# A change to a kernel

A Trainium2 kernel in Tile for eight cores. Each change is traced through the code before it is run; then its result is given, and at the end why.

## The inputs

From the reference program:

~~~python
D_MODEL = 1024
BATCH = 1
SEQ = 512
DEPTH = 1
CHUNK = 64
CONV_WIDTH = 512
CONV_KERNEL = 31
RWKV_WIDTH = 512
RWKV_HEAD = 64
RWKV_HEADS = RWKV_WIDTH // RWKV_HEAD
LORA_W = 64
LORA_A = 64
LORA_G = 128
N_EXPERTS = 64
TOP_K = 8
N_GROUPS = 8
TOPK_GROUPS = 4
D_EXPERT = 256
D_SHARED = 256
ROUTED_SCALE = 2.5
EXPERT_BLOCK = 256
RMS_EPS = 1e-6
LN_EPS = 1e-5
GN_EPS = 64e-5
COL_CONV = 2 * CONV_WIDTH
COL_RWKV = 3 * RWKV_WIDTH + LORA_W + LORA_A + LORA_G
COL_GATE = 2 * D_MODEL
D_IN = COL_CONV + COL_RWKV + COL_GATE
kernel_name = 'hybrid_conv_rwkv7_moe_stream_encoder'
_drawn_inputs = setup_float32
def setup_float32(seed: int = 0) -> dict:
    key = jax.random.key(0)
    keys = jax.random.split(key, 40)
    counter = [0]
    def nk():
        k = keys[counter[0]]
        counter[0] += 1
        return k
    def nrm(shape, scale):
        return jax.random.normal(nk(), shape, jnp.float32) * scale
    def gain(shape):
        return 1.0 + nrm(shape, 0.05)
    L, D, CW, RW = DEPTH, D_MODEL, CONV_WIDTH, RWKV_WIDTH
    return {
        'x': nrm((BATCH, SEQ, D), 1.0),
        'c': nrm((BATCH, D), 1.0),
        'w_ada': nrm((L, D, 6 * D), 0.5 * D ** -0.5),
        'b_ada': nrm((L, 6 * D), 0.02),
        'norm_mix_pre': gain((L, D)),
        'norm_mix_post': gain((L, D)),
        'norm_ffn_pre': gain((L, D)),
        'norm_ffn_post': gain((L, D)),
        'w_in': nrm((L, D, D_IN), D ** -0.5),
        'mu_shift': jax.random.uniform(nk(), (L, COL_RWKV), jnp.float32),
        'conv_w': nrm((L, CONV_KERNEL, CW), CONV_KERNEL ** -0.5),
        'conv_b': nrm((L, CW), 0.02),
        'conv_ln_g': gain((L, CW)),
        'conv_ln_b': nrm((L, CW), 0.02),
        'p_conv': nrm((L, CW, D), CW ** -0.5),
        'w0': nrm((L, RW), 1.0) - 1.5,
        'w2': nrm((L, LORA_W, RW), LORA_W ** -0.5),
        'a0': nrm((L, RW), 0.5),
        'a2': nrm((L, LORA_A, RW), 0.5 * LORA_A ** -0.5),
        'g2': nrm((L, LORA_G, RW), LORA_G ** -0.5),
        'k_k': 0.85 + nrm((L, RW), 0.05),
        'k_a': gain((L, RW)),
        'r_k': nrm((L, RWKV_HEADS, RWKV_HEAD), 0.1),
        'gn_g': gain((L, RW)),
        'gn_b': nrm((L, RW), 0.02),
        'p_rwkv': nrm((L, RW, D), RW ** -0.5),
        'w_o': nrm((L, D, D), D ** -0.5),
        'w_router': nrm((L, D, N_EXPERTS), D ** -0.5),
        'b_router': nrm((L, N_EXPERTS), 0.01),
        'we_gate': nrm((L, N_EXPERTS, D, D_EXPERT), D ** -0.5),
        'we_up': nrm((L, N_EXPERTS, D, D_EXPERT), D ** -0.5),
        'we_down': nrm((L, N_EXPERTS, D_EXPERT, D), D_EXPERT ** -0.5),
        'ws_gate': nrm((L, D, D_SHARED), D ** -0.5),
        'ws_up': nrm((L, D, D_SHARED), D ** -0.5),
        'ws_down': nrm((L, D_SHARED, D), D_SHARED ** -0.5),
    }
def setup_float32(seed=0):
    import zlib
    import numpy as np
    out = dict(_drawn_inputs(seed))
    spreads = {}
    factors = {'norm_ffn_post': 4.123, 'conv_b': 2.874, 'conv_ln_b': 3.646, 'k_k': 3.247, 'gn_b': 5.184}
    for name, (base, spread) in spreads.items():
        noise = np.random.default_rng([zlib.crc32(name.encode()), seed]).standard_normal(out[name].shape)
        drawn = base * np.exp(spread * noise) if base else spread * noise
        out[name] = __import__('jax').numpy.asarray(drawn.astype(out[name].dtype))
    for name, factor in factors.items():
        out[name] = (out[name] * factor).astype(out[name].dtype)
    return out
def setup_inputs():
    return {k: jnp.asarray(v).astype(jnp.bfloat16) for k, v in setup_float32(0).items()}
~~~

## The kernel

This version passes the check below. Parts that the changes do not touch are left out, as marked.

~~~python
from contextlib import ExitStack
import concourse.bass as bass
from concourse import mybir
from concourse.kernels.custom_comms import mesh
F32 = mybir.dt.float32
F32R = mybir.dt.float32r
F16 = mybir.dt.float16
I32 = mybir.dt.int32
U32 = mybir.dt.uint32
BF = mybir.dt.bfloat16
AF = mybir.ActivationFunctionType
OP = mybir.AluOpType
AX = mybir.AxisListType
GROUPS = [list(range(8))]
C8 = ("core_a", "core_b", "hbm")
SIZE = {F32: 4, F32R: 4, F16: 2, I32: 4, BF: 2}
def input_shard_spec():
    c2 = (None, C8)
    return {
        "w0": c2, "a0": c2, "k_k": c2, "k_a": c2, "gn_g": c2, "gn_b": c2, "conv_b": c2,
        "r_k": (None, C8, None),
        "w2": (None, None, C8), "a2": (None, None, C8), "g2": (None, None, C8),
        "conv_w": (None, None, C8),
    }
class Arena:
    def __init__(self, pool, base, cap):
        self.pool, self.free_list, self.used = pool, [(base, cap)], {}
    def __call__(self, shape, dt, name):
        n = SIZE[dt]
        for s in shape[1:]:
            n *= s
        n = (n + 31) // 32 * 32
        for i, (o, l) in enumerate(self.free_list):
            if l >= n:
                self.free_list[i:i + 1] = [(o + n, l - n)] if l > n else []
                self.used[name] = (o, n)
                return self.pool.tile(shape, dt, name=name, offset=o)
        raise ValueError(f"arena full at {name} ({n}): {self.free_list}")
    def free(self, *names):
        for nm in names:
            self.free_list.append(self.used.pop(nm))
        self.free_list.sort()
        out = []
        for o, l in self.free_list:
            if out and out[-1][0] + out[-1][1] == o:
                out[-1] = (out[-1][0], out[-1][1] + l)
            else:
                out.append((o, l))
        self.free_list = out
class Logged:
    def __init__(self, eng):
        self.eng, self.log = eng, {}
    def keep(self, name, inst):
        self.log.setdefault(name, []).append(inst)
        return inst
    def __getattr__(self, name):
        return getattr(self.eng, name)
def kernel(tc, ins, outs, dbg=None):
    nc = tc.nc
    out = outs[0]
    V, S, P, T = nc.vector, nc.scalar, nc.gpsimd, Logged(nc.tensor)
    K = T.keep
    pid = nc.partition_id()
    D = lambda name, ap: dbg(name, ap) if dbg else None
    L, H = slice(0, 64), slice(64, 128)
    def bc(ap, n, axis):
        a = ap.unsqueeze(axis)
        shp = list(a.shape)
        shp[axis] = n
        return a.broadcast_to(shp)
    with ExitStack() as es:
# ... lines 72 to 74 left out
        dp = es.enter_context(tc.tile_pool(name="dp", bufs=1, space=bass.MemoryType.DRAM))
        ZB = 32 * 1024
        Z = Arena(pool, 0, ZB)
        A = Arena(pool, ZB, 190 * 1024 - ZB)
        def after(inst, *others, sync=False):
            cl = mybir.DependencyClass.Sync if sync else mybir.DependencyClass.NoSync
            for o in others:
                tc.add_manual_dep(inst.ins, o.ins.name, mybir.DependencyInfo(cl, mybir.DependencyReason.DATA), reason="order")
        tab = {"load": None, "users": []}
        def table(name):
            i = S.preload_act_table_set(name)
            after(i, *tab["users"], *([tab["load"]] if tab["load"] else []))
            tab["load"], tab["users"] = i, []
            return i
        def act(out, in_, func, **kw):
            i = S.activation(out=out, in_=in_, func=func, **kw)
            if func in (AF.Ln, AF.Exp, AF.Silu, AF.Tanh):
                after(i, tab["load"])
                tab["users"].append(i)
            return i
        paced = []
        depth = [4]
        def ldp(out, in_):
            i = nc.sync.dma_start(out=out, in_=in_)
            if len(paced) >= depth[0]:
                after(i, paced[-depth[0]], sync=True)
            paced.append(i)
            return i
        def bank(name, dt=F32):
            return ps.tile([128, 512 if dt == F32 else 1024], dt, name=name, tag="b")
        def fbank(name, dt=F32):
            return pf.tile([128, 512 if dt == F32 else 1024], dt, name=name, tag="f")
        cb = A([128, 16], F32, "cb")
        cols = {}
        def const_col(v):
            if v not in cols:
                i = len(cols)
                V.memset(cb[:, i:i + 1], v)
                cols[v] = i
            return cb[:, cols[v]:cols[v] + 1]
        def cbc(v, n, sl=slice(0, 128)):
            return const_col(v)[sl].broadcast_to([sl.stop - sl.start, n])
        def rsq(o, src, scale, eps, sl=slice(0, 128)):
            i = act(o, src, AF.Ln, scale=scale, bias=const_col(eps)[sl])
            return i, act(o, o, AF.Exp, scale=-0.5)
# ... lines 120 to 208 left out
        def load_gu(e):
            if e not in wgu:
                wgu[e] = A([128, 8, 512], BF, f"wgu{e}")
            for i, nm in enumerate(("we_gate", "we_up")):
                wv = ins[nm][0, bass.ds(pid + 8 * e, 1)].rearrange("o (k p) n -> p (o k) n", p=128)
                for j in range(2):
                    ldp(out=wgu[e][:, 4 * j:4 * j + 4, i * 256:(i + 1) * 256], in_=wv[:, 4 * j:4 * j + 4])
# ... lines 216 to 261 left out
        def block16(src, t1, name):
            t0 = A([128, 128], F16, name + "a")
            P.affine_select(out=t0[:], in_=src[:], pattern=[[-16, 8], [0, 16]], compare_op=OP.is_ge, fill=0.0, base=0, channel_multiplier=1)
            P.affine_select(out=t1, in_=t0[:], pattern=[[16, 8], [0, 16]], compare_op=OP.is_ge, fill=0.0, base=15, channel_multiplier=-1)
            A.free(name + "a")
# ... lines 267 to 316 left out
        def adamm(w, n, bias, name, tiles=None):
            pm = fbank("pm" + name)
            for i in range(n):
                for k in range(8):
                    alast[0] = K("pm" + name, T.matmul(pm[:, 2 * i:2 * i + 2], w[:, k, i * 128:(i + 1) * 128], cs2[:, k, :], start=(k == 0), stop=(k == 7)))
            m, r = tiles or (A([128, n], F32, "mods" + name), A([128, 8, n], F32, "mod" + name))
            pmv = pm[:, 0:2 * n].rearrange("p (i two) -> p i two", two=2)
            V.tensor_add(out=m[:], in0=pmv[:, :, 0], in1=bias)
            V.tensor_add(out=m[:], in0=m[:], in1=pmv[:, :, 1])
            mesh.tile_mesh_allgather_device(tc, r[:], m[:], "R p f -> S p R f", replica_groups=GROUPS, stream="mod" + name)
            return r[:].rearrange("p r f -> p (r f)")
# ... lines 328 to 362 left out
        after(V.tensor_copy(out=vecC[:, 0:7], in_=pvc[:, 0:7]), hlast)
        after(V.tensor_copy(out=vecC[:, 27:29], in_=pvc[:, 7:9]), hlast)
        after(V.tensor_copy(out=vecB[:, 40:41], in_=pvc[:, 10:11]), hlast)
# ... lines 366 to 373 left out
        def zfull(c0, name, first=None):
            pb = fbank(name)
            for i, k in enumerate(korder):
                m = K(name, T.matmul(pb[:], win[:, k, c0:c0 + 128], hT[:, k, 1:513], start=(i == 0), stop=(i == 7)))
                if first:
                    after(m, first)
            return pb
        zlast = [None]
        def zhl(c0, name, first=None):
            pb = bank(name)
            for h in range(2):
                for i, k in enumerate(korder):
                    zlast[0] = T.matmul(pb[h * 64:(h + 1) * 64, 0:257], win[:, k, c0:c0 + 64], hT[:, k, h * 256:h * 256 + 257], start=(i == 0), stop=(i == 7))
                    if first:
                        after(zlast[0], first)
            return pb
        zg = A([128, 512], F32, "zg")
        def shift_full(pb):
            S.activation(out=zm2[:, 1:513], in_=pb[:], func=AF.Identity, scale=vecB[:, 40:41])
            V.scalar_tensor_tensor(out=zg[:], in0=pb[:], scalar=ommB[:], in1=zm2[:, 0:512], op0=OP.mult, op1=OP.add)
        def shift_hl(pb, i, name, dt=F32, behind=None):
            zm = A([128, 256], F32, "zm" + name)
            z = A([128, 256], dt, "z" + name)
            S.activation(out=zm[:], in_=pb[:, 0:256], func=AF.Identity, scale=vC(i))
            z_i = V.scalar_tensor_tensor(out=z[:], in0=pb[:, 1:257], scalar=ommC[:, i:i + 1], in1=zm[:], op0=OP.mult, op1=OP.add)
            if behind:
                after(z_i, behind)
            A.free("zm" + name)
            return z
        def E(name, dt=F32):
            return A([128, 256], dt, name)
        def c2(t):
            return t.rearrange("p (c t) -> p c t", c=2)
# ... lines 407 to 476 left out
        BG = E("BG")
        GG = E("GG")
# ... lines 479 to 496 left out
        def gram(pairs, name):
            pb = [bank(f"{name}{h}") for h in range(2)]
            for i, (l, r) in enumerate(pairs):
                for c in (0, 2, 1, 3):
                    o = i * 256 + (c % 2) * 128
                    gl = T.matmul(pb[c // 2][:, o:o + 128], l[hb(c), cs_(c)], r[hb(c), cs_(c)], start=True, stop=True)
            return pb, gl
        class M:
            def __init__(self, tiles, i):
                self.tiles, self.i = tiles, i
            def __call__(self, c):
                return self.tiles[c // 2][:, self.i, c % 2, :]
        evs = [None, None]
        def evac(h, o, i, scale=None):
            if h == 0:
                evs[h] = S.copy(out=o, in_=i) if scale is None else S.mul(out=o, in_=i, mul=scale)
            else:
                evs[h] = V.tensor_copy(out=o, in_=i) if scale is None else V.tensor_scalar_mul(out=o, in0=i, scalar1=scale)
        def masked(pb, i, mask, n, name):
            tiles = [A([128, n, 2, 128], F16, f"{name}{h}") for h in range(2)]
            for h in range(2):
                src = pb[h][:, i * 256:(i + n) * 256].rearrange("p (n c t) -> p n c t", n=n, c=2)
                V.tensor_mul(out=tiles[h][:], in0=src, in1=bc(mask, 2, 2))
            return [M(tiles, k) for k in range(n)]
        def stage(name, specs, scale=None):
            n = len(specs)
            tiles = [A([128, n, 2, 128], F16, f"{name}{h}") for h in range(2)]
            for h in range(2):
                pb = bank(f"p{name}{h}")
                for i, terms in enumerate(specs):
                    for c in (2 * h, 2 * h + 1):
                        o = (2 * i + c % 2) * 128
                        for t, (l, r) in enumerate(terms):
                            T.matmul(pb[:, o:o + 128], idh[:] if l is None else l(c), r(c), start=(t == 0), stop=(t == len(terms) - 1))
                evac(h, tiles[h][:].rearrange("p n c t -> p (n c t)"), pb[:, 0:n * 256], scale)
            return [M(tiles, k) for k in range(n)]
        def drop(*names):
            A.free(*[f"{n}{h}" for n in names for h in range(2)])
        pL, glast = gram([(At, Bt), (Bt, At)], "pL")
        L16, LT16 = masked(pL, 0, mA[:], 2, "X1")
        X2, X2T = stage("X2", [[(LT16, L16)], [(L16, LT16)]])
        TT0t = [A([128, 1, 2, 128], F16, f"TT0{h}") for h in range(2)]
        for h in range(2):
            P.tensor_sub(out=TT0t[h][:, 0], in0=bc(idh[:], 2, 1), in1=LT16.tiles[h][:, 1])
        TT0 = M(TT0t, 0)
        (Lo,) = masked(pL, 0, lo[:].unsqueeze(1), 1, "Lo")
        pMT, _ = gram([(Kt, At), (Bt, Rt)], "pMT")
        X4, X4T = stage("X4", [[(X2T, X2)], [(X2, X2T)]])
        (TT1,) = stage("TT1", [[(None, TT0), (X2, TT0)]])
        MT, PTn = masked(pMT, 0, mB[:], 2, "MB")
        drop("X1", "X2", "TT0")
        U = A([128, 4, 5, 64], F16, "U")
        for h in range(2):
            pt = bank(f"pt{h}")
            for c in (2 * h, 2 * h + 1):
                for i, (l, r) in enumerate(((At, dgm), (Bt, dgn), (Kt, dge), (zv, None))):
                    rr = id2r[hb(c), :] if r is None else r[hb(c), c % 2, :]
                    o = i * 128 + (c % 2) * 64
                    T.matmul(pt[:, o:o + 64], l[hb(c), cs_(c)], rr, start=True, stop=True)
            S.copy(out=U[:, 2 * h:2 * h + 2, 1:5], in_=pt[:].rearrange("p (i c f) -> p c i f", i=4, c=2))
        Btk = lambda c: U[:, c, 2, :]
        Ket = lambda c: U[:, c, 3, :]
        Vt = lambda c: U[:, c, 4, :]
        (X8,) = stage("X8", [[(X4T, X4)]])
        (TT2,) = stage("TT2", [[(None, TT1), (X4, TT1)]])
        pmv = bank("pmv")
        for c in range(4):
            T.matmul(pmv[:, c * 64:(c + 1) * 64], MT(c), Vt(c), start=True, stop=True)
        S.copy(out=U[:, :, 0, :], in_=pmv[:, 0:256].rearrange("p (c f) -> p c f", c=4))
        (TT3,) = stage("TT3", [[(None, TT2), (X8, TT2)]])
        drop("X4", "TT1", "X8", "TT2")
        pQT, _ = gram([(Kt, Rt)], "pQT")
        (QT,) = masked(pQT, 0, ui[:].unsqueeze(1), 1, "QT")
        VA = lambda c: U[:, c, 0:2, :].rearrange("p i f -> p (i f)")
        Nn, NTn = stage("N1", [[(TT3, Lo)], [(Lo, TT3)]], -1.0)
        (W0,) = stage("W0", [[(TT3, VA)]])
        drop("TT3", "Lo")
        N2, N2T = stage("N2", [[(NTn, Nn)], [(Nn, NTn)]])
        (W1_,) = stage("W1", [[(None, W0), (NTn, W0)]])
        drop("N1", "W0")
        N4T, W2 = stage("N4", [[(N2, N2T)], [(None, W1_), (N2T, W1_)]])
        drop("N2", "W1")
        (W3,) = stage("W3", [[(None, W2), (N4T, W2)]])
        drop("N4")
        TX = lambda c: W3(c)[:, 0:64]
        W1 = lambda c: W3(c)[:, 64:128]
        pH = bank("pH")
        T.matmul(pH[L, 0:64], Ket(0), Vt(0), start=True, stop=False)
        T.matmul(pH[L, 0:64], Btk(0), TX(0), start=False, stop=True)
        pG = bank("pG")
        G = A([128, 64], F16, "G")
        for c in (1, 2):
            K("pG", T.matmul(pG[hb(c), 0:64], W1(c), Btk(c), start=True, stop=True))
        Sh = A([128, 2, 64], F16, "Sh")
        V.tensor_copy(out=Sh[L, 1, :], in_=pH[L, 0:64])
        for c in (1, 2):
            V.scalar_tensor_tensor(out=G[hb(c), :], in0=id2[hb(c), :], scalar=dc[hb(c), c % 2:c % 2 + 1], in1=pG[hb(c), 0:64], op0=OP.mult, op1=OP.add)
        pS = [bank("pS2"), bank("pS3")]
        for c in (1, 2):
            o = pS[c - 1][H, 0:64]
            T.matmul(o, Ket(c), Vt(c), start=True, stop=False)
            T.matmul(o, Btk(c), TX(c), start=False, stop=False)
            K(f"pS{c}", T.matmul(o, G[hb(c), :], Sh[hb(c), c % 2, :], start=False, stop=True))
            V.tensor_copy(out=Sh[H, c - 1, :], in_=o)
        pRh = bank("pRh")
        for c in (1, 2, 3):
            K("pRh", T.matmul(pRh[hb(c), cs_(c)], W1(c), PTn(c), start=True, stop=True))
        Rh = E("Rh", F16)
        for c in (1, 2, 3):
            rh_i = V.scalar_tensor_tensor(out=Rh[hb(c), cs_(c)], in0=f(Rt)[hb(c), cs_(c)], scalar=em[hb(c), c % 2:c % 2 + 1], in1=pRh[hb(c), cs_(c)], op0=OP.mult, op1=OP.add)
        pY = bank("pY")
        for c in range(4):
            o = pY[hb(c), cs_(c)]
            T.matmul(o, Vt(c), QT(c), start=True, stop=False)
            T.matmul(o, TX(c), PTn(c), start=False, stop=(c == 0))
            if c:
                K("pY", T.matmul(o, Sh[hb(c), c % 2, :], Rh[hb(c), cs_(c)], start=False, stop=True))
        pcz = zfull(448, "pcz", rlast)
        act(ecv[:], pcz[64:128, :], AF.Tanh, scale=0.5)
        V.scalar_tensor_tensor(out=ub[0:64, 30:542], in0=ecv[:], scalar=1.0, in1=pcz[0:64, :], op0=OP.add, op1=OP.mult)
        S.copy(out=ub[64:128, 29:541], in_=ub[0:64, 30:542])
        pE = zfull(128, "pE", rlast)
        shift_full(pE)
        act(zg[:], zg[:], AF.Tanh, scale=0.5)
        V.tensor_scalar(out=sgh[:], in0=zg[:], scalar1=0.5, scalar2=0.5, op0=OP.mult, op1=OP.add)
        pg = fbank("pg")
        for h in range(2):
            T.matmul(pg[h * 64:(h + 1) * 64, 0:256], lg2[:], sgh[:, h * 256:(h + 1) * 256], start=True, stop=True)
        S.copy(out=gT[:], in_=pg[:, 0:256])
        pvb = fbank("pvb", BF)
        vlast = T.transpose(pvb[0:64, 0:20], stC[0:20, :], idb[0:20, 0:20])
        after(vlast, glast)
        T.transpose(pvb[64:128, 0:20], stC[0:20, :], idb[0:20, 0:20])
        after(T.transpose(pvb[:, 32:72], stB[0:40, :], idb[0:40, 0:40]), glast)
        after(V.tensor_copy(out=vecC[:, 7:27], in_=pvb[:, 0:20]), hlast)
        V.tensor_scalar_mul(out=vecC[:, 11:27], in0=vecC[:, 11:27], scalar1=0.5)
        after(V.tensor_copy(out=vecB[:, 0:40], in_=pvb[:, 32:72]), hlast)
        P.tensor_scalar_mul(out=hid2[:], in0=id2[:], scalar1=0.5)
        P.tensor_mul(out=cd[:], in0=bc(hid2[:], 16, 1), in1=bc(vecB[:, 24:40], 64, 2))
        pva2 = fbank("pva2", BF)
        K("pva2", T.transpose(pva2[:, 0:22], stA[0:22, :], idb[0:22, 0:22]))
        V.tensor_copy(out=vecA[:, 18:22], in_=pva2[:, 18:22])
        mod2 = adamm(ada2, 4, vecA[:, 18:22], "2", mods2)
        A.free("At", "Bt", "Kt", "zw", "twd", "za")
        st4 = A([128, 4], F32, "st4")
        xjunk = A([128, 512], BF, "xjunk")
        after(S.activation(out=xjunk[:], in_=xo[:], func=AF.Square, accum_out=st4[:, 3:4]), evs[0])
        A.free("xjunk")
        P.tensor_copy(out=wrf[:], in_=wr[:])
        pcv = fbank("pcv")
        for m in range(16):
            for h, sl in ((0, L), (1, H)):
                T.matmul(pcv[sl, 0:256], cd[:, m, :], ub[:, 2 * m + 256 * h:2 * m + 256 * h + 256], start=(m == 0), stop=(m == 15))
        for h, sl in ((0, L), (1, H)):
            S.activation(out=csend[0:64, 4 * h:4 * h + 4].rearrange("p s t -> p (s t)"), in_=pcv[sl, 0:256], func=AF.Identity, bias=vecC[sl, 10:11])
        mesh.tile_mesh_alltoall_device(tc, crecv[0:64], csend[0:64], replica_groups=GROUPS, stream="conv")
        A.free("zm2", "zg", "sgh", "ecv", "ub", "cd", "Rt", "U", "W30", "W31", "Rh", "Sh", "G", "QT0", "QT1", "MB0", "MB1", "zk", "epo")
        V.scalar_tensor_tensor(out=rk[:], in0=zr[:], scalar=vC(7), in1=k2[:], op0=OP.mult, op1=OP.mult)
        pbn = fbank("pbn")
        T.matmul(pbn[:, 0:256], bor[:], rk[:], start=True, stop=True)
        after(V.tensor_mul(out=bon[:], in0=pbn[:, 0:256], in1=zvf), rh_i)
        V.scalar_tensor_tensor(out=BG[:], in0=bon[:], scalar=vC(9), in1=gT[:], op0=OP.add, op1=OP.mult)
        S.mul(out=GG[:], in_=gT[:], mul=vC(8))
        V.scalar_tensor_tensor(out=gg[:, 0:8], in0=mod2[:, 0:8], scalar=0.5, in1=vecB[:, 0:8], op0=OP.mult, op1=OP.mult)
        V.scalar_tensor_tensor(out=gg[:, 8:16], in0=mod2[:, 16:24], scalar=1.0, in1=vecB[:, 8:16], op0=OP.add, op1=OP.mult)
        V.tensor_mul(out=gg[:, 16:24], in0=mod2[:, 24:32], in1=vecB[:, 16:24])
        V.tensor_copy(out=gg[:, 24:32], in_=mod2[:, 8:16])
        prT = bank("prT")
        K("prT", T.transpose(prT[0:32, 0:128], gg[:], idf[:]))
        rT = A([32, 4, 128], F32R, "rT")
        for j in range(4):
            S.mul(out=rT[:, j], in_=prT[0:32, 0:128], mul=mj[:, j:j + 1])
        A.free("rk", "k2", "bon", "zr", "zv")
        yr = E("yr", F32R)
        yr_i = S.copy(out=yr[:], in_=pY[:, 0:256])
        after(table("natural_log_exp_and_others"), yr_i)
        pyd = bank("pyd")
        K("pyd", T.matmul(pyd[:, 0:256], cen[:], yr[:], start=True, stop=True))
        sq2 = E("sq2", F32R)
        S.activation(out=sq2[:], in_=pyd[:, 0:256], func=AF.Square)
        yn = E("yn")
        ynG = V.tensor_mul(out=yn[:], in0=pyd[:, 0:256], in1=GG[:])
        E1 = lambda name, dt=F32: A([64, 8, 64], dt, name)
        pcm = bank("pcm")
        for r in range(8):
            K("pcm", T.matmul(pcm[0:64, 0:64], onesh[0:64, 0:64], crecv[0:64, r, :], start=(r == 0), stop=(r == 7)))
        mneg = A([64, 64], F32, "mneg")
        V.tensor_scalar_mul(out=mneg[:], in0=pcm[0:64, 0:64], scalar1=-1.0 / 512)
        cd0 = E1("cd0")
        cd0_i = V.tensor_add(out=cd0[:], in0=crecv[0:64], in1=bc(mneg[:], 8, 1))
        csq = E1("csq", BF)
        csq_i = S.activation(out=csq[:], in_=cd0[:], func=AF.Square)
        P.tensor_mul(out=cd0[:], in0=cd0[:], in1=bc(vecC[0:64, 11:19], 64, 2))
        pvr = bank("pvr")
        K("pvr", T.matmul(pvr[:, 0:256], bor[:], sq2[:], start=True, stop=True))
        rs2 = E("rs2")
        rs2_i, rs2e_i = rsq(rs2[:], pvr[:, 0:256], 1.0 / 64, 64e-5)
        V.tensor_mul(out=yn[:], in0=yn[:], in1=rs2[:])
        for h, sl in ((0, L), (1, H)):
            V.tensor_add(out=csend[H, 4 * h:4 * h + 4].rearrange("p s t -> p (s t)"), in0=yn[sl, :], in1=BG[sl, :])
        mesh.tile_mesh_alltoall_device(tc, crw[H], csend[H], replica_groups=GROUPS, stream="rwkv")
        crw_i = V.tensor_copy(out=crw[L, 0:4], in_=crw[H, 4:8])
        pcq = bank("pcq")
        for r in range(8):
            K("pcq", T.matmul(pcq[:, 0:64], onesb[0:64, :], csq[:, r, :], start=(r == 0), stop=(r == 7)))
        crs = A([64, 64], F32, "crs")
        crs_i, _ = rsq(crs[:], pcq[0:64, 0:64], 1.0 / 512, 1e-5, L)
        def gain_row(q, cp, pool_):
            prw = pool_(f"prw{q}")
            K(f"prw{q}", T.matmul(prw[:], sel[:, 2 * q:2 * q + 2].rearrange("p h t -> p (h t)"), rT[:].rearrange("p j c -> p (j c)"), start=True, stop=True))
            return cp(out=row[q][:], in_=prw[:])
        G0, G1r, ggr, SH = row
        pC = bank("pC")
        for k in range(8):
            K("pC", T.matmul(pC[0:64, 0:64], gg[:, 24 + k:25 + k].broadcast_to([128, 64]), wrf[:, k, :], start=(k == 0), stop=(k == 7)))
        Cr = A([64, 64], F32, "Cr")
        Cr_i = V.tensor_copy(out=Cr[:], in_=pC[0:64, 0:64])
        pgz = [zfull(576 + 128 * i, f"pgz{i}", rlast) for i in range(2)]
        f2 = lambda t: t[:].rearrange("p k t -> p (k t)")
        r0_i, r1_i_, r3_i = (gain_row(q, cp, bank) for q, cp in ((0, V.tensor_copy), (1, S.copy), (3, S.copy)))
        A.free("yr", "sq2", "yn", "rs2", "GG", "BG", "gT")
        XG = A([128, 512], F32, "XG")
        P.tensor_mul(out=XG[:], in0=xo[:], in1=G1r[:])
        sjunk = A([128, 512], BF, "sjunk")
        table("exp_and_others")
        for i in range(2):
            gs_i = act(gsend[:, :, i, :], pgz[i][:].rearrange("p (s t) -> p s t", s=8), AF.Tanh, scale=0.5)
        mesh.tile_mesh_alltoall_device(tc, grecv[:].rearrange("p r i t -> p r (i t)"), gsend[:].rearrange("p r i t -> p r (i t)"), replica_groups=GROUPS, stream="gates")
        n0 = len(paced)
        load_gu(2)
        after(paced[n0], gs_i, sync=True)
        V.tensor_mul(out=cd0[:], in0=cd0[:], in1=bc(crs[:], 8, 1))
        cda_i = (V.tensor_add(out=cd0[:], in0=cd0[:], in1=bc(vecC[0:64, 19:27], 64, 2)))
        ect = E1("ect")
        ect_i = act(ect[:], cd0[:], AF.Tanh)
        after(r1_i_, ect_i)
        after(r3_i, r1_i_)
        cact = A([128, 4, 64], F16, "cact")
        for h, sl in ((0, L), (1, H)):
            cact_i = V.scalar_tensor_tensor(out=cact[sl], in0=ect[:, 4 * h:4 * h + 4], scalar=1.0, in1=cd0[:, 4 * h:4 * h + 4], op0=OP.add, op1=OP.mult)
            after(cact_i, crw_i)
        after(r0_i, cact_i)
        table("natural_log_exp_and_others")
        pyr = bank("pyr")
        for d in range(8):
            for r in range(4):
                K("pyr", T.matmul(pyr[:, d * 64:(d + 1) * 64], pcr[:, 4 + r, d * 128:(d + 1) * 128], crw[:, r, :], start=(r == 0), stop=(r == 3)))
        pyc = fbank("pyc")
        for d in range(8):
            for r in range(4):
                K("pyc", T.matmul(pyc[:, d * 64:(d + 1) * 64], pcr[:, r, d * 128:(d + 1) * 128], cact[:, r, :], start=(r == 0), stop=(r == 3)))
        yg = A([128, 8, 64], F16, "yg")
        yc = A([128, 8, 64], F16, "yc")
        k8 = lambda ap: ap.rearrange("p (k t) -> p k t", k=8)
        V.scalar_tensor_tensor(out=yg[:], in0=grecv[:, 4:8].rearrange("p r i t -> p (r i) t"), scalar=1.0, in1=k8(pyr[:]), op0=OP.add, op1=OP.mult)
        V.scalar_tensor_tensor(out=yc[:], in0=grecv[:, 0:4].rearrange("p r i t -> p (r i) t"), scalar=1.0, in1=k8(pyc[:]), op0=OP.add, op1=OP.mult)
        A.free("mneg", "crs", "ect", "csq", "cd0", "cact")
        for e in (3, 4, 5):
            load_gu(e)
        Z.free("win", "hT", "ada2")
        wd = Z([128, 8, 2, 1024], BF, "wd")
        def load_d(e):
            wv = ins["we_down"][0, bass.ds(pid + 8 * e, 1)].rearrange("o (k p) n -> p (o k) n", p=128)
            for j in range(2):
                ldp(out=wd[:, e, j], in_=wv[:, j])
        A.free("pcr")
        for e in (6, 7):
            wgu[e] = A([128, 8, 512], BF, f"wgu{e}")
        po = bank("po")
        ysum = A([128, 5, 64], F16, "ysum")
        V.tensor_add(out=ysum[:], in0=yg[:, 3:8], in1=yc[:, 3:8])
        terms = [(yg[:, k], k, "po0") for k in range(3)] + [(yc[:, k], k, "po1") for k in range(3)] + [(ysum[:, k - 3], k, "po1") for k in range(3, 8)]
        for n, (y, k, nm) in enumerate(terms):
            for h, sl in ((0, L), (1, H)):
                K(nm, T.matmul(po[sl, :], y, w_o[:, k, h * 512:(h + 1) * 512], start=(n == 0), stop=(n == len(terms) - 1), tile_position=(0, 64 * h)))
        def warm(n, *prev, name="warm"):
            pdm = bank("pdm")
            for i in range(n):
                w_ = K(name, T.matmul(pdm[:], idh[:], iota1[:], start=True, stop=True))
                after(w_, *prev)
                prev = (w_,)
            return w_
        warm(1)
        after(ynG, cd0_i)
        after(rs2_i, csq_i)
        after(crs_i, rs2e_i)
        lg = T.log
        order = lg["pY"] + lg["pgz0"][:2] + lg["prT"] + lg["pgz0"][2:4] + lg["pyd"] + lg["pgz0"][4:6] + lg["pcm"] + lg["pgz0"][6:] + lg["pvr"] + lg["pgz1"][:3] + lg["pcq"]
        order += lg["pC"] + lg["pgz1"][3:] + lg["prw0"] + lg["prw1"] + lg["prw3"] + lg["pyr"] + lg["pyc"] + lg["po0"] + lg["po1"] + lg["warm"]
        for a, b in zip(order, order[1:]):
            after(b, a)
        N = lambda name, dt=F32: A([128, 512], dt, name)
        S.activation(out=sjunk[:], in_=po[:], func=AF.Square, accum_out=st4[:, 0:1])
        Aa = N("Aa")
        V.tensor_mul(out=Aa[:], in0=po[:], in1=G0[:])
        qjunk = N("qjunk", BF)
        V.scalar_tensor_tensor(out=qjunk[:], in0=Aa[:], scalar=2.0, in1=xo[:], op0=OP.mult, op1=OP.mult, accum_out=st4[:, 1:2])
        q3_i = S.activation(out=sjunk[:], in_=Aa[:], func=AF.Square, accum_out=st4[:, 2:3])
        AG = N("AG")
        P.tensor_mul(out=AG[:], in0=Aa[:], in1=G1r[:])
        pq1 = bank("pq1")
        pq_i = T.matmul(pq1[:, 0:1], pair[:], st4[:, 0:1], start=True, stop=True)
        after(pq_i, lg["warm"][-1])
        w1 = warm(9, pq_i, name="warm1")
        r1 = A([128, 1], F32, "r1")
        _, r1_i = rsq(r1[:], pq1[:, 0:1], 0.25 / 1024, 1e-6)
        after(q3_i, r1_i)
        t1 = A([128, 1], F32, "t1")
        t2 = A([128, 1], F32, "t2")
        V.scalar_tensor_tensor(out=t1[:], in0=st4[:, 2:3], scalar=r1[:], in1=st4[:, 1:2], op0=OP.mult, op1=OP.add)
        t2_i = V.scalar_tensor_tensor(out=t2[:], in0=t1[:], scalar=r1[:], in1=st4[:, 3:4], op0=OP.mult, op1=OP.add)
        pq2 = bank("pq2")
        pq2_i = T.matmul(pq2[:, 0:1], pair[:], t2[:], start=True, stop=True)
        after(pq2_i, w1)
        w2 = warm(2, pq2_i, name="warm1")
        r2 = A([128, 1], F32, "r2")
        rsq(r2[:], pq2[:, 0:1], 1.0 / 1024, 1e-6)
        u = N("u")
        after(V.scalar_tensor_tensor(out=u[:], in0=AG[:], scalar=r1[:], in1=XG[:], op0=OP.mult, op1=OP.add), t2_i)
        h2t = N("h2t", F16)
        h2_i = V.scalar_tensor_tensor(out=h2t[:], in0=u[:], scalar=r2[:], in1=SH[:], op0=OP.mult, op1=OP.add)
        hall = [A([128, 4, 512], F16, f"hall{h}") for h in range(2)]
        for h, sl in ((0, L), (1, H)):
            mesh.tile_mesh_allgather_device(tc, hall[h][:], h2t[sl], "R (q a) f -> S (R a) q f", sizes={"q": 4, "a": 16}, replica_groups=GROUPS, stream=f"rows{h}")
        gain_row(2, S.copy, fbank)
        A.free("sel", "rT")
        puT = bank("puT")
        for j in range(4):
            pu_i = T.transpose(puT[:, j * 128:(j + 1) * 128], u[:, j * 128:(j + 1) * 128], idf[:])
            after(pu_i, w2)
        w3 = warm(1, pu_i, name="warm1")
        uT = [A([128, 2, 2, 64], F32, f"uT{j}") for j in range(2)]
        for j in range(2):
            S.copy(out=uT[j][:].rearrange("p j h t -> p (j h t)"), in_=puT[:, j * 256:j * 256 + 256])
        ph = bank("ph", F16)
        for j in range(4):
            ph_i = T.transpose(ph[:, j * 128:(j + 1) * 128], h2t[:, j * 128:(j + 1) * 128], idh[:])
        h2h = A([128, 4, 2, 64], F16, "h2h")
        V.tensor_copy(out=h2h[:].rearrange("p j h t -> p (j h t)"), in_=ph[:, 0:512])
        plg = bank("plg")
        for k in range(8):
            lg_i = T.matmul(plg[0:64, 0:64], uT[k // 4][:, k // 2 % 2, k % 2, :], wrf[:, 4 * (k % 2) + k // 2, :], start=(k == 0), stop=(k == 7))
        after(lg_i, ph_i)
        rt = lambda name, n=64, dt=F32: A([64, n], dt, name)
        lgt = rt("lgt")
        V.scalar_tensor_tensor(out=lgt[:], in0=plg[0:64, 0:64], scalar=r2[0:64], in1=Cr[:], op0=OP.mult, op1=OP.add)
        x1t = N("x1t")
        x1_i = V.scalar_tensor_tensor(out=x1t[:], in0=Aa[:], scalar=r1[:], in1=xo[:], op0=OP.mult, op1=OP.add)
        after(x1_i, h2_i)
        A.free("w_o", "yc", "yg", "ysum", "XG", "AG", "u", "row0", "row1", "row3", "qjunk", "sjunk")
        hgA = [A([128, 4, 8, 128], F16, f"hgA{i}") for i in range(2)]
        yacc = [[A([128, 2, 512], F16, f"yacc{h}{p}") for p in range(2)] for h in range(2)]
        for h in range(2):
            for p in range(2):
                P.memset(yacc[h][p][:], 0.0)
        yac = lambda h, q: yacc[h][q // 2][:, q % 2]
        sc = rt("sc")
        act(sc[:], lgt[:], AF.Exp, scale=-1.0)
        V.tensor_scalar_add(out=sc[:], in0=sc[:], scalar1=1.0)
        V.reciprocal(out=sc[:], in_=sc[:])
        bi = rt("bi")
        V.tensor_add(out=bi[:], in0=sc[:], in1=brb[:])
        m8 = rt("m8")
        for g in range(8):
            V.max(out=m8[:, g * 8:(g + 1) * 8], in_=bi[:, g * 8:(g + 1) * 8])
        gs = rt("gs", 8)
        m8v = m8[:].rearrange("p (g j) -> p g j", g=8)
        V.tensor_add(out=gs[:], in0=m8v[:, :, 0], in1=m8v[:, :, 1])
        gm = rt("gm", 8)
        V.max(out=gm[:], in_=gs[:])
        pen = rt("pen", 8)
        V.tensor_scalar(out=pen[:], in0=gs[:], scalar1=gm[:, 3:4], scalar2=2e30, op0=OP.is_ge, op1=OP.mult)
        mkd = rt("mkd")
        V.scalar_tensor_tensor(out=mkd[:].rearrange("p (g j) -> p g j", g=8), in0=bc(pen[:], 8, 2), scalar=-1e30, in1=bi[:].rearrange("p (g j) -> p g j", g=8), op0=OP.add, op1=OP.min)
        t8 = rt("t8", 8)
        V.max(out=t8[:], in_=mkd[:])
        gw = rt("gw")
        gw_i = V.scalar_tensor_tensor(out=gw[:], in0=mkd[:], scalar=t8[:, 7:8], in1=sc[:], op0=OP.is_ge, op1=OP.mult)
        gall = A([128, 4, 64], F32, "gall")
        mesh.tile_mesh_allgather_device(tc, gall[:], gw[:], "R (q a) e -> S (R a) q e", sizes={"q": 4, "a": 16}, replica_groups=GROUPS, stream="route")
        n0 = len(paced)
        depth[0] = 8
        for e in range(8):
            load_d(e)
        for e in (6, 7):
            load_gu(e)
        after(paced[n0], gw_i, sync=True)
        table("silu_and_others")
        psg = bank("psg")
        for m in range(4):
            for k in range(8):
                psg_i = T.matmul(psg[:, m * 64:(m + 1) * 64], wsg[:, k, m * 128:(m + 1) * 128], h2h[:, k % 4, k // 4, :], start=(k == 0), stop=(k == 7))
        w6 = warm(8, psg_i, name="warm1")
        sa = A([128, 128], F32, "sa")
        act(sa[:], psg[:, 0:128], AF.Silu)
        sah = A([128, 2, 64], F16, "sah")
        sah_i = V.tensor_mul(out=sah[:].rearrange("p m t -> p (m t)"), in0=sa[:], in1=psg[:, 128:256])
        after(sah_i, gw_i)
        pys = bank("pys")
        for h, sl in ((0, L), (1, H)):
            for m in range(2):
                pys_i = T.matmul(pys[sl, :], sah[:, m, :], wsd[:, m, h * 512:(h + 1) * 512], start=(m == 0), stop=(m == 1))
                after(pys_i, w6)
        ysh = A([128, 512], F16, "ysh")
        S.copy(out=ysh[:], in_=pys[:])
        A.free("wrf", "gsend", "grecv", "csend", "crecv", "crw", "cen", "us", "uin", "mA", "mB", "lo", "dgm", "dge", "dgn", "id2", "lw2", "lg2", "hid2", "stB", "stC", "stA", "stB1", "stC1")
        rot = {}
        def R(shape, dt, name, n=2):
            if name not in rot:
                rot[name] = [[A(shape, dt, f"{name}_{i}") for i in range(n)], 0]
            r = rot[name]
            r[1] += 1
            return r[0][(r[1] - 1) % len(r[0])]
        mine_ = lambda reg: gall[:].rearrange("p q (j c) -> p q j c", c=8)[:, :, :, bass.ds(reg, 1)].rearrange("p q j o -> p q (j o)")
        mask = A([128, 4, 8], F16, "mask")
        V.tensor_single_scalar(out=mask[:], in_=mine_(vpid), scalar=0.0, op=OP.is_gt)
        gnorm = A([128, 4], F32, "gnorm")
        gsel = A([128, 4, 8], F16, "gsel")
        w4 = warm(2, pys_i, name="warm1")
        ppos = bank("ppos")
        ppos_i = T.matmul(ppos[:, 0:32], ui[:], mask[:].rearrange("p b j -> p (b j)"), start=True, stop=True)
        after(ppos_i, w4)
        w5 = warm(1, ppos_i, name="warm1")
        posm = A([128, 4, 8], F16, "posm")
        V.tensor_mul(out=posm[:], in0=ppos[:, 0:32].rearrange("p (b j) -> p b j", b=4), in1=mask[:])
        st = A([128, 2, 4, 4, 32], F16, "st")
        sg = A([128, 2, 4, 4, 32], F16, "sg")
        def one_hot(eg):
            e_ = slice(4 * eg, 4 * eg + 4)
            return V.tensor_tensor(out=st[:, eg], in0=bc(posm[:, :, e_], 32, 3), in1=iota1[:, 0:32].unsqueeze(1).unsqueeze(1).broadcast_to([128, 4, 4, 32]), op=OP.is_equal)
        one_hot(0)
        mask64 = A([128, 4, 64], F16, "mask64")
        V.tensor_single_scalar(out=mask64[:], in_=gall[:], scalar=0.0, op=OP.is_gt)
        m64 = mask64[:].rearrange("p b e -> p (b e)")
        pct = fbank("pct")
        after(T.matmul(pct[:, 0:256], ui[:], m64, start=True, stop=True), w5)
        T.matmul(pct[:, 256:512], onesh[:], m64, start=True, stop=True)
        cnt = A([128, 64], F32, "cnt")
        V.tensor_reduce(out=cnt[:], in_=pct[:, 256:512].rearrange("p (b e) -> p e b", b=4), axis=AX.X, op=OP.max)
        flag = A([128, 192], F16, "flag")
        for q in range(3):
            P.tensor_single_scalar(out=flag[:, q * 64:(q + 1) * 64], in_=cnt[:], scalar=32.0 * (q + 1), op=OP.is_gt)
        tot = A([128, 1], F32, "tot")
        nit = A([128, 24], F32, "nit")
        nrf = A([128, 1], F32, "nrf")
        nrem = A([128, 1], I32, "nrem")
        vev, gor = [], []
        def gather(eg, ks, vec):
            for k in ks:
                pb = (bank, fbank)[k % 4 == 3 and (eg > 0 or k < 4)]("pga")
                for q in range(4):
                    g_i = T.matmul(pb[:, q * 128:(q + 1) * 128], hall[k // 4][:, q, (k % 4) * 128:(k % 4 + 1) * 128], st[:, eg, q].rearrange("p e s -> p (e s)"), start=True, stop=True)
                    if gor:
                        after(g_i, gor[-1])
                    gor.append(g_i)
                o = hgA[eg][:, :, k, :].rearrange("p e (q s) -> p q e s", q=4)
                src = pb[:].rearrange("p (q e s) -> p q e s", q=4, e=4)
                if k in vec:
                    vev.append(V.tensor_copy(out=o, in_=src))
                else:
                    S.copy(out=o, in_=src)
        gather(0, range(8), (1, 3, 6))
        after(V.reduce_sum(out=tot[:], in_=flag[:], axis=AX.X), vev[2])
        V.scalar_tensor_tensor(out=nit[:], in0=firsts[:], scalar=tot[:], in1=onesf[:, 0:24], op0=OP.is_le, op1=OP.mult, accum_out=nrf[:])
        nrem_i = V.tensor_copy(out=nrem[:], in_=nrf[:])
        after(one_hot(1), nrem_i)
        mul = []
        def gate_up(hg, wg_, alloc):
            pgu = alloc("pgu")
            for m in range(4):
                for k in range(8):
                    T.matmul(pgu[:, m * 128:(m + 1) * 128], wg_[:, k, m * 128:(m + 1) * 128], hg[:, k, :], start=(k == 0), stop=(k == 7))
            return pgu
        def glu(pgu, *prev):
            si = R([128, 256], F32, "si")
            after(act(si[:], pgu[:, 0:256], AF.Silu), *prev)
            at = R([128, 2, 128], F16, "at")
            mul.append(V.tensor_mul(out=at[:].rearrange("p m s -> p (m s)"), in0=si[:], in1=pgu[:, 256:512]))
            return at
        def stage_g(hg, wg_):
            return glu(gate_up(hg, wg_, bank))
        def stage_d(at, wd_, yo):
            for n in range(2):
                py = bank("py")
                for m in range(2):
                    T.matmul(py[:], at[:, m, :], wd_[:, m, n * 512:(n + 1) * 512], start=(m == 0), stop=(m == 1))
                if n == 0:
                    S.copy(out=yo[:, 0:512], in_=py[:])
                else:
                    V.tensor_copy(out=yo[:, 512:1024], in_=py[:])
# ... lines 987 to 990 left out
        def prepare():
            pos_i = V.tensor_mul(out=pos64[:], in0=pct[:, 0:256].rearrange("p (b e) -> p b e", b=4), in1=mask64[:])
            V.tensor_tensor_scan(out=rank[:], data0=onesh[:, 0:1].broadcast_to([128, 192]), data1=flag[:], initial=0.0, op0=OP.mult, op1=OP.add)
            V.tensor_mul(out=rank[:], in0=rank[:], in1=flag[:])
            V.reduce_sum(out=gnorm[:], in_=gall[:], axis=AX.X)
            V.tensor_scalar_mul(out=gnorm[:], in0=gnorm[:], scalar1=0.4)
            V.reciprocal(out=gnorm[:], in_=gnorm[:])
            return pos_i
# ... lines 999 to 1047 left out
        def combine(S_, y_, h, acc, c0=0, c1=512):
            pd = [(bank, fbank)[c0 == 0 and h == 1 and q >= 2 and c1 < 512](f"pd{q}") for q in range(4)]
            n0 = len(S_)
            for q in (1, 3):
                if acc:
                    T.matmul(pd[q][:, 0:c1 - c0], idh[:], yac(h, q)[:, c0:c1], start=True, stop=False)
            for n in range(n0):
                for q in range(4):
                    sl = slice(32 * q, 32 * q + 32)
                    T.matmul(pd[q][:, 0:c1 - c0], S_[n][sl, :], y_[n][sl, h * 512 + c0:h * 512 + c1], start=(n == 0 and not (acc and q % 2)), stop=(n == n0 - 1), tile_position=(32 * q, 0))
            return pd
# ... lines 1059 to 1141 left out
~~~

## The check

Each version is built for the chip and then run in the instruction-level simulator with its race detector on. The run must end, and the outputs must be finite and agree with the reference within bounds. A version can fail by a data race, a semaphore race, a deadlock, NaN or inf, wrong values, a read of memory that it has not written, or a refusal by the build. The simulator fills memory that was never written with NaN and refuses most reads of bytes that still belong to an earlier tile. Tile gives a tile its slot at its first write; tiles of one tag take their slots in the order in which the code first writes them, while other ready work may be reordered; a deadlock over slots is found when the kernel is built.

## Change 1, to the kernel above

~~~diff
--- before.py
+++ after.py
@@ -730,6 +730,7 @@
         ect = E1("ect")
         ect_i = act(ect[:], cd0[:], AF.Tanh)
         after(r1_i_, ect_i)
+        after(Cr_i, cda_i)
         after(r3_i, r1_i_)
         cact = A([128, 4, 64], F16, "cact")
         for h, sl in ((0, L), (1, H)):
@@ -782,7 +783,7 @@
         after(crs_i, rs2e_i)
         lg = T.log
         order = lg["pY"] + lg["pgz0"][:2] + lg["prT"] + lg["pgz0"][2:4] + lg["pyd"] + lg["pgz0"][4:6] + lg["pcm"] + lg["pgz0"][6:] + lg["pvr"] + lg["pgz1"][:3] + lg["pcq"]
-        order += lg["pC"] + lg["pgz1"][3:] + lg["prw0"] + lg["prw1"] + lg["prw3"] + lg["pyr"] + lg["pyc"] + lg["po0"] + lg["po1"] + lg["warm"]
+        order += lg["pC"] + lg["pgz1"][3:] + lg["prw0"] + lg["prw1"] + lg["pyr"] + lg["prw3"] + lg["pyc"] + lg["po0"] + lg["po1"] + lg["warm"]
         for a, b in zip(order, order[1:]):
             after(b, a)
         N = lambda name, dt=F32: A([128, 512], dt, name)
~~~

### Trace

1. Hunk one adds `after(Cr_i, cda_i)`: the VectorE copy from bank `pC` to `Cr` gets a no-semaphore order edge behind the VectorE add that finishes `cd0`. Hunk two swaps two lists in `order`: `prw3` (1 matmul) moves from before `pyr` to after it (8×4 = 32 matmuls). Tiles touched are `pC`, `prw3` and `pyr`, all from `bank`, tag "b". No shape, index or semaphore line changes.

2. Hunk one, names: `Cr_i = V.tensor_copy(out=Cr[:], in_=pC[0:64, 0:64])` is set earlier, and `cda_i` is the `tensor_add` on `cd0` a few lines above the new line. Both names exist, and both instructions are on VectorE, so the edge needs only queue order.

3. Hunk one, question: can `cda_i` need something that needs `Cr_i`? Back from `cda_i`: the multiply of `cd0` by `crs`; `crs` from `rsq(crs[:], pcq[0:64, 0:64], ...)`; `pcq` from `csq`; `csq` from the first `cd0`, which uses `mneg` from `pcm`. The GpSimd multiply by `vecC` is on the same path. The banks in that path, `pcm`, `pvr` (through `after(crs_i, rs2e_i)`) and `pcq`, are all written before `pC`. Nothing there reads `Cr`, and the first reader of `Cr` is `lgt`, far later. No cycle arises here.

4. Hunk one, slots: `pC` now stays live until after `cda_i`. The later tiles `prw0`, `prw1`, `prw3`, `pyr` may wait for that slot, but `cda_i` needs none of them, so the slot does come free. The pool's `bufs` is in lines left out, and this argument does not depend on it. Existing edges of the same form, such as `after(r0_i, cact_i)`, point from an earlier to a later instruction without a cycle too: `cact_i` needs `ect`, `cd0` and `crw_i`, not `row[0]`.

5. Hunk two, the edges. The loop `for a, b in zip(order, order[1:]): after(b, a)` makes each matmul follow its predecessor. Before the change the end ran prw0, prw1, prw3, pyr[0]...pyr[31], pyc[0]. Now it runs prw0, prw1, pyr[0]...pyr[31], prw3, pyc[0]. So prw3 must be scheduled after pyr[31], and transitively after pyr[0].

6. Hunk two, the code order of first writes with tag "b". The generator `for q, cp in ((0, V.tensor_copy), (1, S.copy), (3, S.copy))` passes `bank` to `gain_row` and is unpacked at once. Trip 1 makes and writes `prw0`, trip 2 `prw1`, trip 3 `prw3`. Only much later comes `pyr = bank("pyr")` with its matmul at d=0, r=0. Both call `ps.tile(..., tag="b")`, and in each case the matmul is the first write. In that tag the sequence is therefore pC, prw0, prw1, prw3, pyr, po, pdm.

7. Question: could `pyr` take a slot ahead of `prw3` because a slot is free? A tile gets its slot at its first write, and tiles of one tag are first written in the code's order. So pyr[0] may not be placed until prw3 has been placed. The edge from step 5 holds prw3 until pyr[31], which follows pyr[0]. The circle is prw3 → pyr[31] → pyr[0] → prw3. More free banks do not open it, since it is the order within the tag, not the count, that blocks.

8. Cross-check that the old list respects this rule. Its tag "b" names run pY, prT, pyd, pcm, pvr, pcq, pC, prw0, prw1, prw3, pyr, po, pdm, which is the order of the `bank` calls. The `fbank` names `pgz0`, `pgz1`, `pyc` are interleaved but have the separate tag "f", where their own order holds. The new list makes the only inversion within one tag. For the same reason `pyc` could be moved freely against `pyr`, but `prw3` cannot.

9. Data side, in brief: `prw3` reads `sel` and `rT`, freed only after `gain_row(2, ...)`, and writes `row[3]`, first read as `SH` in `h2t`. Without the circle the values would be unchanged. `after(r3_i, r1_i_)` adds no block.

10. Weighing: hunk one is harmless. Hunk two asks for an order of first writes opposite to the one tag "b" imposes, on every schedule. The forecast is that the scheduler finds no instruction it can place there and the build reports a deadlock, before any simulation.

Verdict before the run: it deadlocks (chance of passing: 8 in 100).

### Result

The version deadlocked.

~~~text
concourse.bass_interp.DeadlockException: Deadlock detected!
Tile yacc00_1377 (needed by I-1381, InstMemset from kernel.py::852) is waiting for a slot of tag 'offset=36448 bytes=2048 bufs=1 align_bytes=32' of pool 'sb' (bufs=1); all of that tag's slots are held by XG_1146.
Tile oall0_2504 (needed by I-2507, InstRemoteDMABroadcastHostgenTriggerAnt from custom_comms/mesh.py::135) is waiting for a slot of tag 'offset=90400 bytes=4096 bufs=1 align_bytes=32' of pool 'sb' (bufs=1); live tiles on the bytes of that tag's free slots: wgu0_207.
Tile yacc11_1380 (needed by I-1384, InstMemset from kernel.py::852) is waiting for a slot of tag 'offset=166432 bytes=2048 bufs=1 align_bytes=32' of pool 'sb' (bufs=1); all of that tag's slots are held by row0_620.
Tile oall1_2516 (needed by I-2519, InstRemoteDMABroadcastHostgenTriggerAnt from custom_comms/mesh.py::135) is waiting for a slot of tag 'offset=95008 bytes=4096 bufs=1 align_bytes=32' of pool 'sb' (bufs=1); live tiles on the bytes of that tag's free slots: wgu0_207, wgu1_212.
If the tiles on a line above must be live at the same time, raise bufs= for their tag or give some of them another tag.
If tiles on the same bytes must be live at the same time, give one of them other bytes, for example with offset= or a larger ring window.
Core 0, ins I-1144, InstMatmult from kernel.py::706 deadlocked waiting for instruction I-1203, InstMatmult from kernel.py::744 to start in instruction I-1144
Core 0, ins I-1145, InstTensorCopy from kernel.py::707 deadlocked waiting for instruction I-1144, InstMatmult from kernel.py::706 to complete in instruction I-1145
Core 0, ins I-1172, InstMatmult from kernel.py::744 deadlocked waiting for instruction I-1144, InstMatmult from kernel.py::706 to start in instruction I-1172
Core 0, ins I-1173, InstMatmult from kernel.py::744 deadlocked waiting for instruction I-1144, InstMatmult from kernel.py::706 to start in instruction I-1173
[cut]
~~~

## Trying a fix

Step 7 found it: I-1144, the `prw3` matmul (line 706), waits for I-1203 in `pyr` (744), while I-1172 in `pyr` waits for I-1144. The repair moves `gain_row(3)` behind the `pyr` loop, keeping the new order. The message is cut.

~~~diff
--- before.py
+++ after.py
@@ -714,5 +714,5 @@
         pgz = [zfull(576 + 128 * i, f"pgz{i}", rlast) for i in range(2)]
         f2 = lambda t: t[:].rearrange("p k t -> p (k t)")
-        r0_i, r1_i_, r3_i = (gain_row(q, cp, bank) for q, cp in ((0, V.tensor_copy), (1, S.copy), (3, S.copy)))
+        r0_i, r1_i_ = (gain_row(q, cp, bank) for q, cp in ((0, V.tensor_copy), (1, S.copy)))
         A.free("yr", "sq2", "yn", "rs2", "GG", "BG", "gT")
         XG = A([128, 512], F32, "XG")
@@ -732,5 +732,4 @@
         after(r1_i_, ect_i)
         after(Cr_i, cda_i)
-        after(r3_i, r1_i_)
         cact = A([128, 4, 64], F16, "cact")
         for h, sl in ((0, L), (1, H)):
@@ -743,4 +742,6 @@
             for r in range(4):
                 K("pyr", T.matmul(pyr[:, d * 64:(d + 1) * 64], pcr[:, 4 + r, d * 128:(d + 1) * 128], crw[:, r, :], start=(r == 0), stop=(r == 3)))
+        r3_i = gain_row(3, S.copy, bank)
+        after(r3_i, r1_i_)
         pyc = fbank("pyc")
         for d in range(8):
~~~

Tag "b" now first writes `prw0`, `prw1`, `pyr`, `prw3`, `po`, the same sequence as `order`, so the circle is gone. `prw3` needs a slot while `pyr` is live, but `pC`, `prw0` and `prw1` are released by work that needs neither. `row[3]` is still written before `h2t` reads it, and `rT` is freed later. The `yacc` and `oall` waits look like consequences; a left-out count could hide another fault, though this is unlikely. Chance of passing: 90 in 100.

The patched version passed the check.

The pass confirms that the circle was the only fault the check met, and that `pC` held behind `cda_i` starves no slot; nothing was run on a chip. The patch cures the fault for the check and keeps both hunks, giving up only the old code place of `gain_row(3, ...)`. Handing that call `fbank` likely would also do, but is not run.

## Why change 1 failed

The rule that decides is that tiles of one tag are first written in code order, whatever the number of free slots. A hand-written `order` may choose only among schedules that keep it. Before the change the list named the "b" tiles in the order of their `bank` calls, so its edges did not go against that rule.

On a chip. The build stops while the instructions are being ordered, so no program exists and nothing reaches a chip.

On a chip. The build stops while the instructions are being ordered, so no program exists and nothing reaches a chip.

The trace in hindsight. Steps 5 to 7 decided it and hold. The patched version keeps `after(Cr_i, cda_i)`, which bears out steps 3 and 4: there is no cycle and no starved slot there. Step 4 touched the left-out `bufs` but did not rest on it. Step 8 holds that `prw3` cannot move against `pyr`: that is so for the list alone, and the patched version moves it together with its `gain_row` call. Step 8's remark that `pyc` could move freely against `pyr` is not run.

To carry over. When a hand-written instruction order is permuted, list for each pool tag the tiles whose first writes it moves, and check that their order still matches the order in which the code first writes them; where it does not, move the code with the list, give the tile another tag whose order fits, or leave the list as it was.
